# Transformer block: modulated norm, gated attention, pooling mixers, convolutional feed-forward

A Trainium2 kernel in Tile, and a series of changes to it. Each change is traced through the code, then its result is given.

The kernel normalises `x`, transposes it, modulates it into split high and low parts `HI` and `LO`, and computes projections as three float32r matmuls per product. Attention runs as 32 items, one per head and 256-row chunk: score biases and row minima on DVE, `exp` on Activation, transposes and value matmuls on TensorE. Between these steps `fill` emits matmuls of the remaining projections and later of the output projection, while `bg` advances generators in `urgent`, `pools` and `lazy` that load weights, evacuate results and re-split `mixed` into `HI` and `LO`. Tags with fixed slot counts share SBUF and PSUM; within `attention` the DVE and Activation orders follow emission. The rest of the output projection, the feed-forward and the final norm come afterwards.

## The inputs

The reference program's inputs, by name, type and shape:

~~~text
x: float32 [1, 1024, 1024]
c: float32 [1, 1024]
mod_w: float32 [1, 1024, 6144]
mod_b: float32 [1, 6144]
norm1_g: float32 [1, 1024]
norm2_g: float32 [1, 1024]
w_in: float32 [1, 1024, 2056]
b_f: float32 [1, 8]
pool_w: float32 [1, 4, 128, 128]
pool_scale: float32 [1, 512]
w_out: float32 [1, 1024, 1024]
ffn_up: float32 [1, 1024, 5632]
ffn_conv_w: float32 [1, 3, 5632]
ffn_conv_b: float32 [1, 5632]
ffn_down: float32 [1, 2816, 1024]
final_g: float32 [1024]
~~~

## The kernel

This version passes the check below. Parts that the changes do not touch are left out, as marked.

~~~python
from contextlib import ExitStack
import concourse.bass as bass
import concourse.tile as tile
from concourse import mybir
from concourse.masks import make_identity
from concourse._compat import with_exitstack
F32 = mybir.dt.float32
R = mybir.dt.float32r
BF16 = mybir.dt.bfloat16
AF = mybir.ActivationFunctionType
ALU = mybir.AluOpType
S = 1024
D = 1024
NH = 8
DH = 64
AW = 512
DFF = 2816
NF = DFF // 128
KT = D // 128
TT = S // 128
EPS = 1e-6
BIG = 1e30
WINS = (2, 4, 8, 16)
ZORD = ('q1', 'k1', 'q2', 'k2', 'u2', 'q3', 'k3', 'u1', 'u0')
NB = (1, 1, 1)
PY = 1
XL = 0
X0 = 1
FW = (2, 1)
NB2 = (1, 2, 2)
NB2_AT = 24
WW = 1
SPLITS = (7, 6, 0, 1, 2)
ENG = {mybir.EngineType.DVE, mybir.EngineType.Activation}
QUOTA = [18, 24, 27, 27, 6, 9, 15, 18, 6, 9, 15, 18, 12, 15, 21, 24, 12, 15, 21, 24, 9, 12, 18, 21, 9, 12, 15, 21, 9, 15, 18, 21]
WARM = (16, 80, 15, 15, 10)
NV = 6
LOJ = 7
SPLIT_AT = 27
WO_AT = 27
WOL = {22: 0, 24: 1, 25: 2}
@with_exitstack
def kernel_body(
    ctx: ExitStack,
    tc: tile.TileContext,
    x, c, mod_w, mod_b, norm1_g, norm2_g, w_in, b_f, pool_w, pool_scale,
    w_out, ffn_up, ffn_conv_w, ffn_conv_b, ffn_down, final_g, out,
):
    nc = tc.nc
    x = x[0]
    out = out[0]
    mod_w, mod_b, w_in, w_out = mod_w[0], mod_b[0], w_in[0], w_out[0]
    ffn_up, ffn_conv_w, ffn_conv_b, ffn_down = ffn_up[0], ffn_conv_w[0], ffn_conv_b[0], ffn_down[0]
    norm1_g, norm2_g, pool_w, pool_scale, b_f = norm1_g[0], norm2_g[0], pool_w[0], pool_scale[0], b_f[0]
    cp = ctx.enter_context(tc.tile_pool(name="cp", bufs=1))
    sb = ctx.enter_context(tc.tile_pool(name="sb", bufs=1))
    ps_ctx = ExitStack()
    ps = {"a": ps_ctx.enter_context(tc.tile_pool(name="psa", bufs=1, space=bass.MemoryType.PSUM))}
    dr = ctx.enter_context(tc.tile_pool(name="dr", bufs=1, space=bass.MemoryType.DRAM))
    def T(tag, shape, dt, name, bufs):
        return sb.tile(shape, dt, tag=tag, name=name, bufs=bufs)
    def Tv(name, shape=(128, 1024), dt=R):
        return T("v", list(shape), dt, name, 8)
    def Tqk(name, shape=(128, 1024), dt=R):
        return T("qk", list(shape), dt, name, 9)
    def Tp(name, shape=(128, 1024), dt=F32):
        return T("p", list(shape), dt, name, 5)
    def Tpt(name, shape=(128, 512), dt=R):
        return T("pt", list(shape), dt, name, 4)
    def Tfb(name):
        return T("fb", [128, 1024], F32, name, 2)
    def Tmx(name, shape=(128, 1024), dt=F32):
        return T("mx", list(shape), dt, name, 8)
    def Twr(name, shape=(128, 512), dt=F32):
        return T("wr", list(shape), dt, name, 3)
    def Tw(name, shape=(128, 512)):
        return T("w", list(shape), R, name, 6)
    def Ts(name, w, dt=F32):
        return T("sm", [128, 8], dt, name, 16)[:, 0:w]
    def S2(name):
        return ps["b"].tile([128, 1024], F32, tag="s2", name=name, bufs=2)
    def B1(name):
        if "b" in ps:
            return ps["b"].tile([128, 512], F32, tag="b1", name=name, bufs=4)
        return ps["a"].tile([128, 512], F32, tag="a1", name=name, bufs=8)
    def f(ap):
        return ap.bitcast(F32)
    mm = nc.tensor.matmul
    ident = cp.tile([128, 128], F32, name="ident")
    make_identity(nc, ident)
    ones = cp.tile([128, 128], F32, name="ones")
    nc.gpsimd.memset(ones, 1.0)
    tri = cp.tile([128, 128], F32, name="tri")
    nc.gpsimd.affine_select(out=tri, in_=ones, pattern=[[1, 128]], base=0, channel_multiplier=-1,
                            compare_op=ALU.is_ge, fill=0.0)
    identb = cp.tile([128, 128], BF16, name="identb")
    nc.vector.tensor_copy(out=identb, in_=ident)
    maskb = cp.tile([128, 128], BF16, name="maskb")
    nc.gpsimd.memset(maskb, 0.0)
    nc.gpsimd.affine_select(out=maskb, in_=maskb, pattern=[[-1, 128]], base=0, channel_multiplier=1,
                            compare_op=ALU.is_ge, fill=BIG)
    ET = mybir.EngineType
    order = ExitStack()
# ... lines 104 to 112 left out
    HIb = sb.tile([128, KT, S], R, tag="hi", name="HIb", bufs=1)
    LOb = sb.tile([128, KT, S], R, tag="lo", name="LOb", bufs=1)
    HI = [HIb[:, k, :] for k in range(KT)]
    LO = [LOb[:, k, :] for k in range(KT)]
    xt = {}
    def load_x(t):
        xt[t] = Tmx(f"x{t}")
        nc.sync.dma_start(out=xt[t], in_=x[t * 128:(t + 1) * 128, :])
    UCOL = 3 * AW + NH
# ... lines 122 to 124 left out
    def su_load(i, hf):
        raw = su_raw[i, hf] = Twr(f"sur{i}", (128, 4, 128))
        nc.sync.dma_start(out=raw, in_=w_in[hf * 512:(hf + 1) * 512, su_cols[i]:su_cols[i] + 128]
                          .rearrange("(k p) c -> p k c", p=128))
    def su_split(i, hf, eng):
        raw = su_raw[i, hf]
        h, l = su_w[i]
        h, l = h[:, hf * 4:hf * 4 + 4, :], l[:, hf * 4:hf * 4 + 4, :]
        nc.scalar.copy(out=h, in_=raw)
        eng.tensor_sub(out=l, in0=raw, in1=f(h))
    modv = mod_w.rearrange("(k p) (g j b) -> g j p k b", p=128, g=6, b=128)
    mst = {}
    def load_mod_d(j):
        st = []
        for hf in range(2):
            m = (Tqk if j < 4 else Tmx)("mst", (128, 4, 2, 128), F32)
            for g in range(2):
                nc.sync.dma_start(out=m[:, :, g, :], in_=modv[g, j][:, hf * 4:hf * 4 + 4, :])
            st.append(m)
        mst[j] = st
    wv_raw = {}
    wf_raw = cp.tile([128, KT, 8], F32, name="wf_raw")
    def load_wv(vh):
        r = []
        for hf in range(2):
            m = Tp("wvr", (128, 4, 256))
            nc.sync.dma_start(out=m, in_=w_in[hf * 512:(hf + 1) * 512, 2 * AW + vh * 256:2 * AW + vh * 256 + 256]
                              .rearrange("(k p) c -> p k c", p=128))
            r.append(m)
        wv_raw[vh] = r
# ... lines 155 to 161 left out
    def warm(n):
        w = B1("warm")
        for _ in range(n):
            mm(w[:, 0:128], lhsT=identb, rhs=identb, start=True, stop=True)
    warm(WARM[0])
    colA = cp.tile([128, 64], F32, name="colA")
# ... lines 168 to 171 left out
    cact = cp.tile([128, 9, 3], F32, name="cact")
# ... lines 173 to 182 left out
    def rstd_a(ss, name, w=1):
        a = Ts(name + "a", w)
        y = Ts(name + "y", w)
        nc.vector.tensor_scalar(out=a, in0=ss, scalar1=1.0 / D, scalar2=EPS, op0=ALU.mult, op1=ALU.add)
        nc.scalar.activation(out=y, in_=a, func=AF.Sqrt)
        return a, y
    def rstd_b(a, y, name, w=1):
        t = Ts(name + "t", w)
        nc.vector.reciprocal(out=y, in_=y)
        nc.vector.tensor_mul(out=t, in0=y, in1=y)
        nc.vector.scalar_tensor_tensor(out=t, in0=t, scalar=-0.5, in1=a, op0=ALU.mult, op1=ALU.mult)
        nc.vector.scalar_tensor_tensor(out=y, in0=t, scalar=1.5, in1=y, op0=ALU.add, op1=ALU.mult)
        return y
    def rstd_of(ss, name, w=1):
        return rstd_b(*rstd_a(ss, name, w), name, w)
    nps = {}
    sst = {}
    def norm_sq(t):
        if t % 2 == 0:
            sst[t // 2] = Ts("ss", 2)
        junk = Tfb("junk")
        nc.scalar.activation(out=junk, in_=xt[t], func=AF.Square, accum_out=sst[t // 2][:, t % 2:t % 2 + 1])
    def norm_scale(t):
        a, y = rs[t // 2]
        rstd_b(a, y, "n1", 2)
        nc.vector.tensor_scalar(out=xt[t], in0=xt[t], scalar1=y[:, 0:1], scalar2=None, op0=ALU.mult)
        nc.gpsimd.tensor_scalar(out=xt[t + 1], in0=xt[t + 1], scalar1=y[:, 1:2], scalar2=1.0,
                                op0=ALU.mult, op1=ALU.mult)
    def norm_T(t, gs=range(4)):
        for g in gs:
            tp = nps[t, g] = B1("tp")
            for q in range(4):
                j, i = g * 2 + q // 2, q % 2
                nc.tensor.transpose(tp[:, q * 128:(q + 1) * 128], xt[t + i][:, j * 128:(j + 1) * 128], ident)
    xT = {}
    def norm_evac(t, g):
        for j in (2 * g, 2 * g + 1):
            if j not in xT:
                xT[j] = (Tp if j < 5 else Tv if j < 7 else Tqk)(f"xT{j}", (128, 1024), F32)
            o = xT[j][:, t * 128:(t + 2) * 128]
            i_ = nps[t, g][:, (j % 2) * 256:(j % 2) * 256 + 256]
            if g % 2 == 0 or t > 3:
                nc.scalar.copy(out=o, in_=i_)
            else:
                nc.vector.tensor_copy(out=o, in_=i_)
    A1 = cp.tile([128, 8], F32, name="A1")
    H1 = cp.tile([128, 8], F32, name="H1")
    pms, accs = {}, {}
    def mod_pe(j):
        pm = pms[j] = B1("pm")
        for g in range(2):
            for k in range(NV, KT):
                mm(pm[:, 0:2], lhsT=mst[j][1][:, k % 4, g, :], rhs=cact[:, k, 1 - g:3 - g],
                   start=g == 0 and k == NV, stop=False)
    def mod_dve(j, k0=0, k1=KT):
        if k0 == 0:
            accs[j] = Ts2("accd")
        acc = accs[j]
        for k in range(k0, k1):
            m = mst[j][k // 4][:, k % 4]
            if k == 0:
                nc.vector.tensor_scalar(out=acc, in0=m, scalar1=cact[:, 0, 1:2], scalar2=None, op0=ALU.mult)
            else:
                nc.vector.scalar_tensor_tensor(out=acc, in0=m, scalar=cact[:, k, 1:2], in1=acc,
                                               op0=ALU.mult, op1=ALU.add)
    def mod_end(j):
        fresh = j not in pms
        pm = B1("pm") if fresh else pms[j]
        for g in range(2):
            mm(pm[:, 0:2], lhsT=accs[j][:, g, :], rhs=one_z[:, 1 - g:3 - g], start=fresh and g == 0, stop=g == 1)
        nc.scalar.activation(out=A1[:, j:j + 1], in_=pm[:, 1:2], func=AF.Identity, scale=n1_col[:, j:j + 1],
                             bias=nb[:, j:j + 1])
        nc.scalar.activation(out=H1[:, j:j + 1], in_=pm[:, 0:1], func=AF.Identity, bias=mb_col[:, j:j + 1])
    def Ts2(name):
        return Tpt(name, (128, 2, 128), F32)
    def make_hT(j, ch, eng):
        sl = slice(ch * 512, (ch + 1) * 512)
        raw = xT[j][:, sl]
        t = (Tpt if j < 5 else Twr if ch == 0 else Tmx)("hf", (128, 512), F32)
        nc.scalar.activation(out=HI[j][:, sl], in_=raw, func=AF.Identity, scale=A1[:, j:j + 1], bias=H1[:, j:j + 1])
        nc.scalar.activation(out=t, in_=raw, func=AF.Identity, scale=A1[:, j:j + 1], bias=H1[:, j:j + 1])
        eng.tensor_sub(out=LO[j][:, sl], in0=t, in1=f(HI[j][:, sl]))
    def su_mm(j, ch, parts=(0, 1, 2)):
        if j == 0 and 0 in parts:
            su_ps.update({(i, ch): B1(f"psu{i}{ch}") for i in range(3)})
        for n in parts:
            w, act = ((0, HI), (0, LO), (1, HI))[n]
            for i in range(3):
                mm(su_ps[i, ch], lhsT=su_w[i][w][:, j, :], rhs=act[j][:, ch * 512:(ch + 1) * 512],
                   start=j == 0 and n == 0, stop=j == KT - 1 and n == 2)
# ... lines 273 to 298 left out
    def make_wv(vh):
        r = []
        for _ in wv_gen(vh, r):
            pass
        return r
    rs = {}
    def norm_pair(t):
        rs[t // 2] = rstd_a(sst[t // 2], "n1", 2)
# ... lines 307 to 340 left out
    for i in range(3):
        su_split(i, 0, nc.gpsimd)
    norm_T(6, (0, 1))
    norm_evac(6, 0)
# ... lines 345 to 353 left out
    su_mm(0, 0, (1, 2))
    make_hT(0, 1, nc.gpsimd)
    for i in range(3):
        su_load(i, 1)
# ... lines 358 to 363 left out
    for j in range(KT):
# ... lines 365 to 372 left out
        if j + 1 < KT:
            eng = nc.gpsimd if j + 1 < LOJ else nc.vector
            make_hT(j + 1, 0, eng)
            make_hT(j + 1, 1, eng)
        for i in {1: (0, 1), 2: (2,)}.get(j, ()):
            su_split(i, 1, nc.gpsimd)
        if j == 6:
            next(w0g, 0)
# ... lines 381 to 388 left out
    nc.sync.dma_start(out=rowsB[56:100, :], in_=ffn_conv_w[0].rearrange("(a b) -> a b", b=128))
    rowsC = Tpt("rowsC", (128, 128), F32)
    nc.sync.dma_start(out=rowsC[0:88, :], in_=ffn_conv_w[1:3].rearrange("w (a b) -> (w a) b", b=128))
    colB = cp.tile([128, 188], F32, name="colB")
    pb = B1("pb")
    nc.tensor.transpose(pb[:, 0:100], rowsB[0:100, :], ident[0:100, 0:100])
    nc.tensor.transpose(pb[:, 100:188], rowsC[0:88, :], ident[0:88, 0:88])
    nc.vector.tensor_copy(out=colB, in_=pb[:, 0:188])
    n2_col, psc_col, cb_col = colB[:, 0:8], colB[:, 8:12], colB[:, 12:56]
    cw_col = [colB[:, 56 + 44 * w:56 + 44 * (w + 1)] for w in range(3)]
    bfb = cp.tile([128, NH], F32, name="bfb")
    nc.sync.dma_start(out=bfb, in_=b_f.partition_broadcast(128))
    invc = cp.tile([128, 16], F32, name="invc")
    for i in range(16):
        nc.gpsimd.memset(invc[:, i:i + 1], 1.0 / (i + 1))
    mixed, mixed_done = {}, set()
    qk = {}
    def evac_q_gen(p, psq):
        qs = [Tqk(f"qa{p}"), Tqk(f"qb{p}")]
        lo = Tqk(f"ql{p}")
        for ch in range(2):
            sl = slice(ch * 512, (ch + 1) * 512)
            nc.scalar.activation(out=qs[1][:, sl], in_=psq(ch), func=AF.Copy, scale=-0.125)
        yield 1
        for ch in range(2):
            sl = slice(ch * 512, (ch + 1) * 512)
            nc.vector.scalar_tensor_tensor(out=lo[:, sl], in0=psq(ch), scalar=-0.125, in1=f(qs[1][:, sl]),
                                           op0=ALU.mult, op1=ALU.subtract)
        nc.sync.dma_start(out=f(qs[0][0:64, :]), in_=f(qs[1][0:64, :]))
        nc.sync.dma_start(out=f(qs[0][64:128, :]), in_=f(lo[0:64, :]))
        nc.sync.dma_start(out=f(qs[1][0:64, :]), in_=f(lo[64:128, :]))
        qk[p] = qs
        yield
    def evac_k_gen(p, psk):
        k0, k1 = [Tqk(f"k{n}{p}") for n in range(2)]
        kl = (Tmx if p in (1, 2) else Tqk)(f"kl{p}", dt=R)
        for ch in range(2):
            sl = slice(ch * 512, (ch + 1) * 512)
            nc.scalar.copy(out=k1[:, sl], in_=psk(ch))
        yield 1
        for ch in range(2):
            sl = slice(ch * 512, (ch + 1) * 512)
            nc.vector.tensor_sub(out=kl[:, sl], in0=psk(ch), in1=f(k1[:, sl]))
        nc.sync.dma_start(out=f(k0[0:64, :]), in_=f(k1[0:64, :]))
        nc.sync.dma_start(out=f(k0[64:128, :]), in_=f(k1[0:64, :]))
# ... lines 434 to 436 left out
    md = dr.tile([2, D], F32, name="md")
    A2 = cp.tile([128, 8], F32, name="A2")
    H2 = cp.tile([128, 8], F32, name="H2")
    def mod_vec_gen(g):
        acc = Tmx("macc")
        rows = []
        for k in range(KT):
            while len(rows) < min(k + 2, KT):
                m = Tmx("mrow")
                r = len(rows) * 128
                nc.sync.dma_start(out=m, in_=mod_w[r:r + 128, g * D:(g + 1) * D])
                rows.append(m)
            if k == 0:
                yield 1
            m = rows[k]
            if k == 0:
                nc.vector.tensor_scalar(out=acc, in0=m, scalar1=cact[:, 0, 1:2], scalar2=None, op0=ALU.mult)
            else:
                nc.vector.scalar_tensor_tensor(out=acc, in0=m, scalar=cact[:, k, 1:2], in1=acc,
                                               op0=ALU.mult, op1=ALU.add)
            yield 1
        yield 1
# ... lines 459 to 464 left out
        elif g == 4:
            nc.vector.scalar_tensor_tensor(out=A2, in0=pmc, scalar=1.0, in1=mb_col[:, 32:40],
                                           op0=ALU.add, op1=ALU.add)
            nc.vector.tensor_mul(out=A2, in0=A2, in1=n2_col)
        else:
            col = Ts("gcol", 8)
            nc.vector.tensor_add(out=col, in0=pmc, in1=mb_col[:, 8 * g:8 * g + 8])
# ... lines 472 to 476 left out
            nc.vector.tensor_copy(out=gr, in_=pg[0:8, 0:128])
            nc.sync.dma_start(out=md[0 if g == 2 else 1, :].rearrange("(a b) -> a b", b=128), in_=gr)
        yield 1
    def wsplit(src, c0, hf):
        raw = Twr("wraw", (128, 4, 128))
        nc.sync.dma_start(out=raw, in_=src[hf * 512:(hf + 1) * 512, c0:c0 + 128].rearrange("(k p) c -> p k c", p=128))
        h, l = Tw("wh", (128, 4, 128)), Tw("wl", (128, 4, 128))
        nc.scalar.copy(out=h, in_=raw)
        nc.gpsimd.tensor_sub(out=l, in0=raw, in1=f(h))
        return h, l
    def unit_gen(src, c0, name, res):
        t = [B1(name), B1(name)]
        yield from unit_steps(src, c0, lambda ch: t[ch])
        res(lambda ch: t[ch])
        yield
    def unit_steps(src, c0, dst):
        for hf in range(2):
            h, l = wsplit(src, c0, hf)
            for k in range(4):
                kk = hf * 4 + k
                for ch in range(2):
                    for w, act, p0, p1 in ((h, HI, True, False), (h, LO, False, False), (l, HI, False, True)):
                        mm(dst(ch), lhsT=w[:, k, :], rhs=act[kk][:, ch * 512:(ch + 1) * 512],
                           start=kk == 0 and p0, stop=kk == KT - 1 and p1)
                        if (kk, ch) != (KT - 1, 1) or not p1:
                            yield
    def unit(src, c0, name):
        s = S2(name)
        for _ in unit_steps(src, c0, lambda ch: s[:, ch * 512:(ch + 1) * 512]):
            pass
        return s
    def pool_gen(g, us):
        w = WINS[g]
        u = Tmx(f"mix{4 + g}")
        mixed[4 + g] = u
        for ch in range(2):
            nc.scalar.copy(out=u[:, ch * 512:(ch + 1) * 512], in_=us(ch))
        yield 1
        cur = u
        sh = 1
        while sh < w:
            if 2 * sh == w:
                raw = Twr("pwr", (128, 128))
                nc.sync.dma_start(out=raw, in_=pool_w[g])
            nx = Tqk("pw", dt=F32)
            nc.gpsimd.tensor_add(out=nx[:, sh:S], in0=cur[:, sh:S], in1=cur[:, 0:S - sh])
            nc.gpsimd.tensor_copy(out=nx[:, 0:sh], in_=cur[:, 0:sh])
            cur = nx
            sh *= 2
            yield 1
        nc.gpsimd.tensor_mul(out=cur[:, 0:w - 1], in0=cur[:, 0:w - 1], in1=invc[:, 0:w - 1])
        nc.gpsimd.tensor_sub(out=cur[:, 0:w - 1], in0=cur[:, 0:w - 1], in1=u[:, 0:w - 1])
        yield 1
        whl = (Tmx if g == 2 else Tqk)("pwh", (128, 256), R)
        wh, wl = whl[:, 0:128], whl[:, 128:256]
        nc.scalar.copy(out=wh, in_=raw)
        nc.gpsimd.tensor_sub(out=wl, in0=raw, in1=f(wh))
        nc.vector.scalar_tensor_tensor(out=cur[:, w - 1:S], in0=cur[:, w - 1:S], scalar=1.0 / w, in1=u[:, w - 1:S],
                                       op0=ALU.mult, op1=ALU.subtract)
        yield 1
        dh, dl = Tqk("dh"), Tqk("dl")
        nc.scalar.copy(out=dh, in_=cur)
        yield 1
        nc.vector.tensor_sub(out=dl, in0=cur, in1=f(dh))
        yield PY
        pps = [B1("pp"), B1("pp")]
        for ch in range(2):
            sl = slice(ch * 512, (ch + 1) * 512)
            pp = pps[ch]
            mm(pp, lhsT=wh, rhs=dh[:, sl], start=True, stop=False)
            mm(pp, lhsT=wh, rhs=dl[:, sl], start=False, stop=False)
            mm(pp, lhsT=wl, rhs=dh[:, sl], start=False, stop=True)
        yield 1
        for ch in range(2):
            sl = slice(ch * 512, (ch + 1) * 512)
            nc.scalar.activation(out=u[:, sl], in_=pps[ch], func=AF.Copy, scale=psc_col[:, g:g + 1])
            mixed_done.add((4 + g, ch))
        yield 1
    vt = {}
    fl = cp.tile([128, TT, NH], F32, name="fl")
    def v_gen(vh, w):
        n = 264 if vh == 0 else 256
        for t in range(TT):
            if t % 4 == 0:
                for p in (2 * vh, 2 * vh + 1):
                    vt[p, t // 4] = Tv(f"vt{p}", (128, 4, 2, 128))
            pv = B1("psv")
            for k in range(KT):
                h, l = w[k]
                ts_ = slice(t * 128, (t + 1) * 128)
                mm(pv[:, 0:n], lhsT=HI[k][:, ts_], rhs=h, start=k == 0, stop=False)
                mm(pv[:, 0:n], lhsT=HI[k][:, ts_], rhs=l, start=False, stop=False)
                mm(pv[:, 0:n], lhsT=LO[k][:, ts_], rhs=h, start=False, stop=k == KT - 1)
            for i, p in enumerate((2 * vh, 2 * vh + 1)):
                v = vt[p, t // 4]
                src = pv[:, i * 128:(i + 1) * 128].rearrange("p (a b) -> p a b", b=64)
                nc.scalar.copy(out=v[:, t % 4, :, 0:64], in_=src)
                nc.vector.tensor_sub(out=v[:, t % 4, :, 64:128], in0=src, in1=f(v[:, t % 4, :, 0:64]))
            if vh == 0:
                nc.vector.tensor_add(out=fl[:, t, :], in0=pv[:, 256:264], in1=bfb)
            yield
    def chain(*gens):
        for g in gens:
            yield from g
    def take(gen, n):
        for _ in range(n):
            if next(gen, -1) == -1:
                return
# ... lines 585 to 599 left out
    def t64(name):
        return Tpt(name, (128, TT, NH), F32)
# ... lines 602 to 605 left out
    nc.scalar.activation(out=l_, in_=u_, func=AF.Ln)
    nc.vector.scalar_tensor_tensor(out=e_, in0=u_, scalar=-1.0, in1=e_, op0=ALU.add, op1=ALU.subtract)
    nc.vector.reciprocal(out=u_, in_=u_)
    nc.vector.tensor_mul(out=e_, in0=e_, in1=u_)
# ... lines 610 to 613 left out
    lf = cp.tile([128, TT, NH], F32, name="lf")
# ... lines 615 to 619 left out
    Fc = cp.tile([128, TT, NH], F32, name="Fc")
# ... lines 621 to 631 left out
    FT = Tpt("FT", (64, 128), F32)
    nc.vector.tensor_copy(out=FT, in_=pft[0:64, 0:128])
    fd = dr.tile([TT, NH, 128], F32, name="fd")
    nc.sync.dma_start(out=fd.rearrange("a b c -> (a b) c"), in_=FT)
    class Item:
        def __init__(self, h, ch):
            self.h, self.ch = h, ch
            self.p, self.hb = h // 2, h % 2
        def begin(self):
            h, p, ch = self.h, self.p, self.ch
            self.P = []
            if ch == 0:
                if self.hb == 0:
                    mixed[p] = Tmx(f"mix{p}")
                Fb = Tfb("Fb")
                nc.sync.dma_start(out=Fb.rearrange("p (a b) -> p a b", b=128),
                                  in_=fd[:, h, :].partition_broadcast(128))
                fbs[h] = Fb
        def scores(self, b):
            i = 2 * self.ch + b
            Q, Kh, Kl = qk[self.p][self.hb], qk[self.p][2 + self.hb], qk[self.p][4]
            hs = slice(self.hb * 64, self.hb * 64 + 64)
            Fb = fbs[self.h]
            L = (i + 1) * 128
# ... lines 656 to 658 left out
            for n0 in range(0, L, 512):
# ... lines 660 to 667 left out
                nc.vector.tensor_tensor_reduce(out=pt[:, n0:n1], in0=s[:, 0:n], in1=Fb[:, n0:n1], scale=1.0,
                                               scalar=3.0e38, op0=ALU.add, op1=ALU.min, accum_out=mn)
                mns.append(mn)
            if len(mns) > 1:
                mn = Ts("mn", 1)
                nc.vector.tensor_tensor(out=mn, in0=mns[0], in1=mns[1], op=ALU.min)
            self.P.append((pt[:, 0:L], mn))
        def exp(self, b):
            pt, mn = self.P[b]
            rs = Ts("rs", 1)
            nc.scalar.activation(out=pt, in_=pt, func=AF.Exp, scale=-1.0, bias=mn, accum_out=rs)
            self.P[b] = pt, rs
        def norm(self, b):
            pt, rs = self.P[b]
            ri = Ts("ri", 1)
            nc.vector.reciprocal(out=ri, in_=rs)
            nc.gpsimd.tensor_scalar(out=pt, in0=pt, scalar1=ri, scalar2=1.0, op0=ALU.mult, op1=ALU.mult)
            self.P[b] = pt
        def trans(self, kp):
            P, diag = self.P, kp == self.ch
            tp = B1("tpp")
            for kb in range(2):
                k0 = (2 * kp + kb) * 128
                if diag and kb == 1:
                    nc.tensor.transpose(tp[:, 256:384], P[1][:, k0:k0 + 128], ident)
                else:
                    for i in range(2):
                        o = kb * 256 + i * 128
                        nc.tensor.transpose(tp[:, o:o + 128], P[i][:, k0:k0 + 128], ident)
            W = 384 if diag else 512
            ph, pl = Tpt("ph"), Tpt("pl")
            nc.scalar.copy(out=ph[:, 0:W], in_=tp[:, 0:W])
            nc.vector.tensor_sub(out=pl[:, 0:W], in0=tp[:, 0:W], in1=f(ph[:, 0:W]))
            return ph, pl
        def values(self, kp, pp, lo):
            x_ = pp[lo]
            diag = kp == self.ch
            cc = self.ch % 2
            if cc == 0 and kp == 0 and not lo:
                pvs[self.h, self.ch // 2] = B1("pv")
            pv = pvs[self.h, self.ch // 2]
            for kb in range(2):
                b = 2 * kp + kb
                V = vt[self.p, b // 4][:, b % 4, self.hb, :]
                if diag and kb == 1:
                    o = pv[:, cc * 256 + 128:cc * 256 + 256]
                    sl = slice(256, 384)
                else:
                    o = pv[:, cc * 256:cc * 256 + 256]
                    sl = slice(kb * 256, kb * 256 + 256)
                mm(o, lhsT=V, rhs=x_[:, sl], start=b == 0 and not lo, stop=bool(lo and diag and kb == 1))
        def out_gen(self):
            if self.ch % 2:
                half = self.ch // 2
                pv = pvs[self.h, half]
                tv = Tpt("tv", (64, 512), F32)
                nc.scalar.copy(out=tv, in_=pv[64:128, :])
                yield
                nc.vector.tensor_add(out=mixed[self.p][self.hb * 64:self.hb * 64 + 64, half * 512:(half + 1) * 512],
                                     in0=pv[0:64, :], in1=tv)
                if self.hb == 1:
                    mixed_done.add((self.p, half))
                yield
    fbs, pvs = {}, {}
    take(v1, 99)
    items = [Item(h, ch) for h in range(NH) for ch in range(4)]
    NI = len(items)
    urgent, pools, lazy = [], [], []
    split_done, split_started = set(), set()
    slot = [0]
    def add(tasks, gen, wait=0):
        tasks.append([gen, slot[0] + wait])
    def bg(*ns):
        slot[0] += 1
        for tasks, n in zip((urgent, pools, lazy), ns):
            for task in list(tasks):
                while n > 0 and task[1] <= slot[0]:
                    w = next(task[0], -1)
                    if w == -1:
                        tasks.remove(task)
                        break
                    n -= 1
                    task[1] = slot[0] + (w or 0)
    units = []
    for n in ZORD:
        p = int(n[1])
        c0 = {"q": p * 128, "k": AW + p * 128, "u": UCOL + p * 128}[n[0]]
        units.append((n, p, c0))
    wready = []
    def w_gen(c0, hf):
        raw = Twr("wraw", (128, 4, 128))
        nc.sync.dma_start(out=raw, in_=w_in[hf * 512:(hf + 1) * 512, c0:c0 + 128]
                          .rearrange("(k p) c -> p k c", p=128))
        yield WW
        h, l = Tw("wh", (128, 4, 128)), Tw("wl", (128, 4, 128))
        nc.scalar.copy(out=h, in_=raw)
        nc.gpsimd.tensor_sub(out=l, in0=raw, in1=f(h))
        wready.append((h, l))
        yield
    HORD = (1, 0)
    def w_next():
        for n, p, c0 in units:
            for hf in HORD:
                yield w_gen(c0, hf)
    w_it = w_next()
    def w_push():
        g = next(w_it, None)
        if g:
            add(urgent, g, next(g))
    def z_fill():
        for n, p, c0 in units:
            t = [B1("z"), B1("z")]
            for i, hf in enumerate(HORD):
                w_push()
                while not wready:
                    assert urgent
                    bg(1, 0, 0)
                h, l = wready.pop(0)
                for m in range(4):
                    k = 3 - m if hf == 1 else m
                    kk = hf * 4 + k
                    if n == units[-1][0] and m > 0 and kk_ in SPLITS:
                        split_started.add(kk_)
                        add(lazy, split_gen(kk_))
                    kk_ = kk
                    for ch in range(2):
                        for w, act, p0, p1 in ((h, HI, True, False), (h, LO, False, False), (l, HI, False, True)):
                            mm(t[ch], lhsT=w[:, k, :], rhs=act[kk][:, ch * 512:(ch + 1) * 512],
                               start=i == 0 and m == 0 and p0, stop=i == 1 and m == 3 and p1)
                            if not (i == 1 and m == 3 and ch == 1 and p1):
                                yield
            dst = lambda ch, t=t: t[ch]
            if n[0] == "u":
                g = pool_gen(p, dst)
                add(pools, g, next(g))
            else:
                urgent.insert(0, [(evac_q_gen if n[0] == "q" else evac_k_gen)(p, dst), slot[0]])
            yield
    filler = z_fill()
    quota = QUOTA
    def split_gen(m, chs=(0, 1)):
        split_started.add(m)
        while not all((m, ch) in mixed_done for ch in chs):
            yield 1
        for ch in chs:
            sl = slice(ch * 512, (ch + 1) * 512)
            nc.scalar.copy(out=HI[m][:, sl], in_=mixed[m][:, sl])
        yield 1
        for ch in chs:
            sl = slice(ch * 512, (ch + 1) * 512)
            nc.vector.tensor_sub(out=LO[m][:, sl], in0=mixed[m][:, sl], in1=f(HI[m][:, sl]))
        split_done.add(m)
        yield
    KORD = (7, 0, 1, 2, 6, 5, 4, 3)
    wo = {}
    def load_wo(dh, n, mk):
        take(load_wo_gen(dh, n, mk), 9)
    def load_wo_gen(dh, n, mk):
        ds_ = slice(dh * 512, (dh + 1) * 512)
        raws = []
        for i in range(2):
            k = KORD[2 * n + i]
            raws.append(Twr("wor"))
            nc.sync.dma_start(out=raws[i], in_=w_out[k * 128:(k + 1) * 128, ds_])
        yield 2
        h2_, l2_ = mk("woh", (128, 2, 512), R), mk("wol", (128, 2, 512), R)
        for i in range(2):
            h, l = h2_[:, i, :], l2_[:, i, :]
            nc.scalar.copy(out=h, in_=raws[i])
            nc.gpsimd.tensor_sub(out=l, in0=raws[i], in1=f(h))
            wo[dh, KORD[2 * n + i]] = (h, l)
            yield 1
    pos = {}
    def wo_gen(dh, t):
        ts_ = slice(t * 128, (t + 1) * 128)
        po = pos[dh, t] = B1("po")
        for n, k in enumerate(KORD):
            while not (k in split_done and (dh, k) in wo):
                bg(1, 1, 1)
            h, l = wo[dh, k]
            mm(po, lhsT=HI[k][:, ts_], rhs=h, start=n == 0, stop=False)
            yield
            mm(po, lhsT=HI[k][:, ts_], rhs=l, start=False, stop=False)
            yield
            mm(po, lhsT=LO[k][:, ts_], rhs=h, start=False, stop=n == KT - 1)
            yield
    wog = [wo_gen(0, t) for t in range(4)]
    def wo_fill():
        for n, gs in ((5, wog[:2]), (5, wog[2:]), (2, wog)):
            for _ in range(n):
                for g in gs:
                    for _ in range(3):
                        next(g)
                        yield
    wofill = wo_fill()
    def attention():
        for _ in range(2):
            w_push()
        bg(9, 0, 0)
        add(pools, pool3)
        add(lazy, modg)
        for n in range(2):
            items[n].begin()
            for b in range(2):
                items[n].scores(b)
            for b in range(2):
                items[n].exp(b)
            for b in range(2):
                items[n].norm(b)
        late = []
        for n, it in enumerate(items):
            nx = items[n + 2] if n + 2 < NI else None
            if n == SPLIT_AT:
                take(filler, 999)
                bg(9, 0, 0)
                for k in KORD[:-1]:
                    if k not in split_started:
                        add(lazy, split_gen(k))
                add(urgent, load_wo_gen(0, 3, Tmx))
            src = filler if n < WO_AT else wofill
            q = quota[n]
            npos = sum(FW) * (1 + it.ch)
            def fill(w):
                nonlocal q, npos
                m = min(q, -(-q * w // npos))
                take(src, m)
                q -= m
                npos -= w
            if nx:
                while len(qk.get(nx.p, ())) < 5:
                    if not urgent:
                        take(filler, 3)
                    bg(1, 0, 0)
                nx.begin()
                nx.scores(0)
            pp = it.trans(0)
            for g in late:
                take(g, 1)
            if nx and not X0:
                nx.exp(0)
            bg(*(NB if n < NB2_AT else NB2))
            if nx and X0:
                nx.exp(0)
            for kp in range(1, it.ch + 1):
                p2 = it.trans(kp)
                if kp == 1:
                    for g in late:
                        take(g, 9)
                    late = []
                    if n == NI - 2:
                        add(lazy, split_gen(3, (0,)))
                    if nx:
                        nx.norm(0)
                fill(FW[0])
                it.values(kp - 1, pp, 0)
                fill(FW[1])
                it.values(kp - 1, pp, 1)
                pp = p2
                bg(*(NB if n < NB2_AT else NB2))
            if nx:
                nx.scores(1)
                if it.ch == 0:
                    for g in late:
                        take(g, 9)
                    late = []
                    nx.norm(0)
                if not XL:
                    nx.exp(1)
            for g in late:
                take(g, 9)
            late = []
            fill(FW[0])
            it.values(it.ch, pp, 0)
            fill(FW[1])
            it.values(it.ch, pp, 1)
            if XL == 2:
                late.append(it.out_gen())
            if nx:
                late.append(norm_gen(nx))
            if XL < 2:
                late.append(it.out_gen())
            if n in WOL:
                add(urgent, load_wo_gen(0, WOL[n], Tv))
        for g in late:
            take(g, 9)
        while urgent or pools or lazy:
            bg(9, 9, 9)
    def norm_gen(it):
        if XL:
            it.exp(1)
            yield
        it.norm(1)
        yield
    with tc.manual_schedule(engines=ENG):
        attention()
    take(wofill, 999)
    take(modg, 99)
    take(split_gen(3, (1,)), 9)
    g1b = Tfb("g1b")
    nc.sync.dma_start(out=g1b, in_=md[0, :].partition_broadcast(128))
    x1 = []
    hns = {}
    def wo_finish(dh, t):
        ds_ = slice(dh * 512, (dh + 1) * 512)
        if dh == 0:
            x1.append(Tqk(f"x1{t}", (128, 1024), F32))
            nc.sync.dma_start(out=x1[t], in_=x[t * 128:(t + 1) * 128, :])
        tmp = Tpt("ot", (128, 512), F32)
        nc.vector.tensor_mul(out=tmp, in0=pos[dh, t], in1=g1b[:, ds_])
        nc.vector.tensor_add(out=x1[t][:, ds_], in0=x1[t][:, ds_], in1=tmp)
        if dh == 1:
            xn = Tp("xn")
            ss = Ts("ss2", 1)
# ... lines 981 to 984 left out
    def make_h2T(t):
        ts_ = slice(t * 128, (t + 1) * 128)
        xn = hns[t]
        hn = Tp("hn")
        for g in range(2):
# ... lines 990 to 993 left out
            for q in range(4):
                j = g * 4 + q
                o, i_ = hn[:, j * 128:(j + 1) * 128], tp[:, q * 128:(q + 1) * 128]
                if g == 0:
                    nc.scalar.activation(out=o, in_=i_, func=AF.Identity, scale=A2[:, j:j + 1], bias=H2[:, j:j + 1])
                else:
                    nc.vector.tensor_scalar(out=o, in0=i_, scalar1=A2[:, j:j + 1], scalar2=H2[:, j:j + 1],
                                            op0=ALU.mult, op1=ALU.add)
        hv = hn.rearrange("p (a b) -> p a b", b=128)
        nc.scalar.copy(out=HIb[:, :, ts_], in_=hv)
        eng = nc.gpsimd if t < 6 else nc.vector
        eng.tensor_sub(out=LOb[:, :, ts_], in0=hv, in1=f(HIb[:, :, ts_]))
    for t in range(4):
# ... lines 1007 to 1009 left out
    wo_finish(0, 4)
    load_wo(1, 0, Tmx)
    ps_ctx.close()
    ps["b"] = ctx.enter_context(tc.tile_pool(name="psb", bufs=1, space=bass.MemoryType.PSUM))
    for t in range(5, TT):
        take(wo_gen(0, t), 99)
        wo_finish(0, t)
        load_wo(1, t - 4, Tmx if t < 7 else Tv)
    for t in range(TT):
        take(wo_gen(1, t), 99)
# ... lines 1020 to 1026 left out
    def conv(s, jj, name):
        t = Tp(name)
        nc.scalar.activation(out=t, in_=s, func=AF.Identity, scale=cw_col[2][:, jj:jj + 1], bias=cb_col[:, jj:jj + 1])
        for sh, w in ((1, 1), (2, 0)):
            nc.vector.scalar_tensor_tensor(out=t[:, sh:S], in0=s[:, 0:S - sh], scalar=cw_col[w][:, jj:jj + 1],
                                           in1=t[:, sh:S], op0=ALU.mult, op1=ALU.add)
        return t
    act = {}
    def up(j):
        if j == 0:
            sg, sv = up_first()
            order.close()
        else:
            sg = unit(ffn_up, j * 128, "sg")
        tg = conv(sg, j, "tg")
# ... lines 1042 to 1045 left out
        nc.vector.tensor_mul(out=tv, in0=tv, in1=tg)
        ah, al = Tmx("ah", dt=R), Tmx("al", dt=R)
        nc.scalar.copy(out=ah, in_=tv)
        nc.vector.tensor_sub(out=al, in0=tv, in1=f(ah))
# ... lines 1050 to 1075 left out
    def load_wd(j):
        h, l = Tv("wdh"), Tv("wdl")
        for dh in range(2):
            ds_ = slice(dh * 512, (dh + 1) * 512)
            raw = Twr("wdr")
            nc.sync.dma_start(out=raw, in_=ffn_down[j * 128:(j + 1) * 128, ds_])
            nc.gpsimd.tensor_mul(out=raw, in0=raw, in1=g2b[:, ds_])
            nc.scalar.copy(out=h[:, ds_], in_=raw)
            nc.gpsimd.tensor_sub(out=l[:, ds_], in0=raw, in1=f(h[:, ds_]))
        wd[j] = (h, l)
# ... lines 1086 to 1108 left out
    def finish(t):
        o, ss = fin[t]
        st = Ts("st3", 1)
        nc.vector.tensor_add(out=st, in0=ss[:, 0:1], in1=ss[:, 1:2])
        y = rstd_of(st, "n3")
        for dh in range(2):
            ds_ = slice(dh * 512, (dh + 1) * 512)
            nc.vector.scalar_tensor_tensor(out=o[:, ds_], in0=x1[t][:, ds_], scalar=y, in1=fgb[:, ds_],
                                           op0=ALU.mult, op1=ALU.mult)
            nc.sync.dma_start(out=out[t * 128:(t + 1) * 128, ds_], in_=o[:, ds_])
    G = 2
# ... lines 1120 to 1131 left out
_INS = ['x', 'c', 'mod_w', 'mod_b', 'norm1_g', 'norm2_g', 'w_in', 'b_f', 'pool_w', 'pool_scale', 'w_out',
        'ffn_up', 'ffn_conv_w', 'ffn_conv_b', 'ffn_down', 'final_g']
_OUTS = [((1, S, D), 'float32')]
def kernel(**inputs):
# ... lines 1136 to 1142 left out
    for name in _INS:
        a = _np.ascontiguousarray(inputs[name])
        arrays[f"in_{name}_dram"] = a
        args.append(nc.dram_tensor(f"in_{name}_dram", a.shape, _mybir.dt.from_np(a.dtype), kind="ExternalInput").ap())
    for i, (shape, dtype) in enumerate(_OUTS):
        dt = _mybir.dt.from_np(_np.dtype(dtype))
        args.append(nc.dram_tensor(f"out_{i}_dram", shape, dt, kind="ExternalOutput").ap())
# ... lines 1150 to 1155 left out
~~~

## The check

Each version is built for the chip and then run in the instruction-level simulator with its race detector on. The run must end, and the outputs must be finite and agree with the reference within bounds. A version can fail by a data race (a PSUM bank conflict among them), a semaphore race, a deadlock, NaN or inf, wrong values, a read of memory that it has not written, or a refusal by the build. The simulator fills memory that was never written with NaN and refuses most reads of bytes that still belong to an earlier tile. Tile gives a tile its slot at its first write; tiles of one tag take their slots in the order in which the code first writes them, while other ready work may be reordered; a deadlock over slots is found when the kernel is built.

## Change 1, to the kernel above

~~~diff
--- before.py
+++ after.py
@@ -24,15 +24,12 @@
 ZORD = ('q1', 'k1', 'q2', 'k2', 'u2', 'q3', 'k3', 'u1', 'u0')
 NB = (1, 1, 1)
 PY = 1
-XL = 0
-X0 = 1
-FW = (2, 1)
 NB2 = (1, 2, 2)
 NB2_AT = 24
 WW = 1
 SPLITS = (7, 6, 0, 1, 2)
 ENG = {mybir.EngineType.DVE, mybir.EngineType.Activation}
-QUOTA = [18, 24, 27, 27, 6, 9, 15, 18, 6, 9, 15, 18, 12, 15, 21, 24, 12, 15, 21, 24, 9, 12, 18, 21, 9, 12, 15, 21, 9, 15, 18, 21]
+QUOTA = [3 * q for q in [6, 8, 9, 9] + [2, 3, 5, 6] * 2 + [4, 5, 7, 8] * 2 + [3, 4, 6, 7, 3, 4, 5] + [7, 3, 5, 6, 7]]
 WARM = (16, 80, 15, 15, 10)
 NV = 6
 LOJ = 7
@@ -401,7 +398,7 @@
     invc = cp.tile([128, 16], F32, name="invc")
     for i in range(16):
         nc.gpsimd.memset(invc[:, i:i + 1], 1.0 / (i + 1))
-    mixed, mixed_done = {}, set()
+    mixed = {}
     qk = {}
     def evac_q_gen(p, psq):
         qs = [Tqk(f"qa{p}"), Tqk(f"qb{p}")]
@@ -527,7 +524,7 @@
         nc.gpsimd.tensor_mul(out=cur[:, 0:w - 1], in0=cur[:, 0:w - 1], in1=invc[:, 0:w - 1])
         nc.gpsimd.tensor_sub(out=cur[:, 0:w - 1], in0=cur[:, 0:w - 1], in1=u[:, 0:w - 1])
         yield 1
-        whl = (Tmx if g == 2 else Tqk)("pwh", (128, 256), R)
+        whl = Twr("pwh", (128, 256), R)
         wh, wl = whl[:, 0:128], whl[:, 128:256]
         nc.scalar.copy(out=wh, in_=raw)
         nc.gpsimd.tensor_sub(out=wl, in0=raw, in1=f(wh))
@@ -550,7 +547,6 @@
         for ch in range(2):
             sl = slice(ch * 512, (ch + 1) * 512)
             nc.scalar.activation(out=u[:, sl], in_=pps[ch], func=AF.Copy, scale=psc_col[:, g:g + 1])
-            mixed_done.add((4 + g, ch))
         yield 1
     vt = {}
     fl = cp.tile([128, TT, NH], F32, name="fl")
@@ -725,8 +721,6 @@
                 yield
                 nc.vector.tensor_add(out=mixed[self.p][self.hb * 64:self.hb * 64 + 64, half * 512:(half + 1) * 512],
                                      in0=pv[0:64, :], in1=tv)
-                if self.hb == 1:
-                    mixed_done.add((self.p, half))
                 yield
     fbs, pvs = {}, {}
     take(v1, 99)
@@ -780,6 +774,7 @@
             for i, hf in enumerate(HORD):
                 w_push()
                 while not wready:
+                    print("WLATE", n)
                     assert urgent
                     bg(1, 0, 0)
                 h, l = wready.pop(0)
@@ -807,8 +802,6 @@
     quota = QUOTA
     def split_gen(m, chs=(0, 1)):
         split_started.add(m)
-        while not all((m, ch) in mixed_done for ch in chs):
-            yield 1
         for ch in chs:
             sl = slice(ch * 512, (ch + 1) * 512)
             nc.scalar.copy(out=HI[m][:, sl], in_=mixed[m][:, sl])
@@ -843,6 +836,7 @@
         po = pos[dh, t] = B1("po")
         for n, k in enumerate(KORD):
             while not (k in split_done and (dh, k) in wo):
+                print("SLATE", t, k, len(pools), len(lazy))
                 bg(1, 1, 1)
             h, l = wo[dh, k]
             mm(po, lhsT=HI[k][:, ts_], rhs=h, start=n == 0, stop=False)
@@ -886,7 +880,7 @@
                 add(urgent, load_wo_gen(0, 3, Tmx))
             src = filler if n < WO_AT else wofill
             q = quota[n]
-            npos = sum(FW) * (1 + it.ch)
+            npos = 3 + 3 * it.ch
             def fill(w):
                 nonlocal q, npos
                 m = min(q, -(-q * w // npos))
@@ -896,6 +890,7 @@
             if nx:
                 while len(qk.get(nx.p, ())) < 5:
                     if not urgent:
+                        print("LATE", n)
                         take(filler, 3)
                     bg(1, 0, 0)
                 nx.begin()
@@ -903,11 +898,9 @@
             pp = it.trans(0)
             for g in late:
                 take(g, 1)
-            if nx and not X0:
+            if nx:
                 nx.exp(0)
             bg(*(NB if n < NB2_AT else NB2))
-            if nx and X0:
-                nx.exp(0)
             for kp in range(1, it.ch + 1):
                 p2 = it.trans(kp)
                 if kp == 1:
@@ -918,9 +911,9 @@
                         add(lazy, split_gen(3, (0,)))
                     if nx:
                         nx.norm(0)
-                fill(FW[0])
+                fill(2)
                 it.values(kp - 1, pp, 0)
-                fill(FW[1])
+                fill(1)
                 it.values(kp - 1, pp, 1)
                 pp = p2
                 bg(*(NB if n < NB2_AT else NB2))
@@ -931,31 +924,24 @@
                         take(g, 9)
                     late = []
                     nx.norm(0)
-                if not XL:
-                    nx.exp(1)
+                nx.exp(1)
             for g in late:
                 take(g, 9)
             late = []
-            fill(FW[0])
+            fill(2)
             it.values(it.ch, pp, 0)
-            fill(FW[1])
+            fill(1)
             it.values(it.ch, pp, 1)
-            if XL == 2:
-                late.append(it.out_gen())
             if nx:
                 late.append(norm_gen(nx))
-            if XL < 2:
-                late.append(it.out_gen())
+            late.append(it.out_gen())
             if n in WOL:
                 add(urgent, load_wo_gen(0, WOL[n], Tv))
         for g in late:
             take(g, 9)
-        while urgent or pools or lazy:
-            bg(9, 9, 9)
+        bg(99, 99, 99)
+        bg(99, 99, 99)
     def norm_gen(it):
-        if XL:
-            it.exp(1)
-            yield
         it.norm(1)
         yield
     with tc.manual_schedule(engines=ENG):
~~~

The change drops the scheduling constants and `mixed_done`, puts `pwh` in the `wr` tag, emits `nx.exp(0)` before `bg`, and ends `attention` with two `bg(99, 99, 99)` calls. Two things are to be checked: whether every `mixed[m]` half is final in program order before `split_gen` copies it, and whether `pwh`, `pwr` and the other `wr` tiles obtain their three slots without a waiting cycle.

`u0`, the ninth unit of 48 yields, ends as the quotas of items 0–26 reach 432. Its `pool_gen` then needs seven more steps before `u` is final. Item 27 queues `split_gen(4)`, whose `mixed_done` test is gone, so no guard stops it copying raw `u`. That second fault shows only in values; the slots are met first, at build.

`u1` ends at yield 384, in item 23 (375 precede it). Its `pool_gen`, with `w` 4, loads `pwr` in that item's fourth `bg` and reaches `whl = Twr("pwh", (128, 256), R)` in item 25's first. `WOL[24]` has put `load_wo_gen(0, 1, Tv)` in `urgent`, served before `pools`; its first step loads two `wor`. All 3 `wr` slots are taken.

The copy into `wh` waits for a slot. `pwr` is held until `nc.gpsimd.tensor_sub(out=wl, in0=raw, in1=f(wh))`, which needs that copy. Each `wor` is held at least until its own `nc.scalar.copy`, emitted later and therefore behind the blocked copy in Activation's fixed order. The circle closes; attention stalls, and `g1b` gets no `fb` slot.

Verdict: it deadlocks.

Result: the version deadlocked.

~~~text
DeadlockException: Deadlock detected!
Tile g1b_4616 (needed by I-4617, InstDMACopy from kernel.py::953) is waiting for a slot of tag 'fb' of pool 'sb' (bufs=2); all of that tag's slots are held by Fb_3694, Fb_4064.
Tile pwh_4006 (needed by I-4007, InstTensorCopy from kernel.py::529) is waiting for a slot of tag 'wr' of pool 'sb' (bufs=3); all of that tag's slots are held by pwr_3883, wor_4002, wor_4004.
If the tiles on a line above must be live at the same time, raise bufs= for their tag or give some of them another tag.
  line 1136, in kernel: with _tile.TileContext(nc, schedule_with_timeline_sim=True) as tc:
~~~

## Change 2, to the kernel above

~~~diff
--- before.py
+++ after.py
@@ -896,6 +896,7 @@
             if nx:
                 while len(qk.get(nx.p, ())) < 5:
                     if not urgent:
+                        print("LATE", n)
                         take(filler, 3)
                     bg(1, 0, 0)
                 nx.begin()
@@ -903,11 +904,9 @@
             pp = it.trans(0)
             for g in late:
                 take(g, 1)
-            if nx and not X0:
+            if nx:
                 nx.exp(0)
             bg(*(NB if n < NB2_AT else NB2))
-            if nx and X0:
-                nx.exp(0)
             for kp in range(1, it.ch + 1):
                 p2 = it.trans(kp)
                 if kp == 1:
@@ -918,9 +917,9 @@
                         add(lazy, split_gen(3, (0,)))
                     if nx:
                         nx.norm(0)
-                fill(FW[0])
+                fill(2)
                 it.values(kp - 1, pp, 0)
-                fill(FW[1])
+                fill(1)
                 it.values(kp - 1, pp, 1)
                 pp = p2
                 bg(*(NB if n < NB2_AT else NB2))
~~~

The change emits `nx.exp(0)` before the `bg` call instead of after it, writes the `FW` weights as literals inside the `kp` loop, and adds a print. Two things are to be checked: whether the fixed Activation and DVE order with `exp(0)` ahead of the background steps contains no waiting cycle, and whether the `fill` weights in each item still sum to `npos`.

`exp(0)` is one Activation instruction: it works in place on `pt`, reads `mn` and writes `rs`. `nx.scores(0)` produces `pt` and `mn` and is emitted before `it.trans(0)`, so before the `bg` call in either position. Its only new tile is `rs`, in tag `sm` with 16 slots. The two `rs` tiles of the preceding item already have their readers emitted: `norm(0)` in the previous iteration, `norm(1)` by the `take(g, 1)` just above (for `n` 0, both before the loop). Thus `exp(0)` waits only on instructions ahead of it. The background steps now behind it on Activation write nothing it reads. Among those printed, the one that frees PSUM through Activation alone is the last step of `pool_gen`; even with its two `pp`, four `z` or `po` and one `pv` held, `scores(0)` still finds the eighth `a1` slot, so no circle closes. `nx.norm(0)` still follows it, at `kp == 1` or, for `ch` 0, after `nx.scores(1)`.

`FW` is `(2, 1)`, so `npos` starts at 3 × (1 + `it.ch`). The loop makes `it.ch` trips and subtracts 2 + 1 in each; the tail subtracts `FW[0]` and `FW[1]`, another 3. For `ch` 3 that is 9 + 3 = 12. The last `fill` divides by 1 and takes all of `q`. The print reads the loop index `n`.

Verdict: it passes the check.

Result: the version passed the check.

## Change 3, to the kernel above

~~~diff
--- before.py
+++ after.py
@@ -931,31 +931,24 @@
                         take(g, 9)
                     late = []
                     nx.norm(0)
-                if not XL:
-                    nx.exp(1)
+                nx.exp(1)
             for g in late:
                 take(g, 9)
             late = []
-            fill(FW[0])
+            fill(2)
             it.values(it.ch, pp, 0)
-            fill(FW[1])
+            fill(1)
             it.values(it.ch, pp, 1)
-            if XL == 2:
-                late.append(it.out_gen())
             if nx:
                 late.append(norm_gen(nx))
-            if XL < 2:
-                late.append(it.out_gen())
+            late.append(it.out_gen())
             if n in WOL:
                 add(urgent, load_wo_gen(0, WOL[n], Tv))
         for g in late:
             take(g, 9)
-        while urgent or pools or lazy:
-            bg(9, 9, 9)
+        bg(99, 99, 99)
+        bg(99, 99, 99)
     def norm_gen(it):
-        if XL:
-            it.exp(1)
-            yield
         it.norm(1)
         yield
     with tc.manual_schedule(engines=ENG):
~~~

The change replaces the loop that drains `urgent`, `pools` and `lazy` with two `bg(99, 99, 99)` calls, and removes the `XL` branches and `FW` lookups around the item's tail. Two things are to be checked: whether every task left unfinished after those calls completes before its results are read, and whether each item's `exp(1)`, `norm_gen` and `out_gen` keep their required order.

`wo_gen` emits a matmul for `k` only once `k in split_done and (dh, k) in wo`. `wo_fill` yields 30 + 30 + 24 = 84 times, and the quotas of items 27–31 are 21 + 9 + 15 + 18 + 21 = 84. So before the two calls, all four `wog` have passed that test for the first seven of `KORD`. Those splits, and the pools they await through `mixed_done`, are finished. `load_wo_gen(0, 3, Tmx)` has at most `k` = 3 left, one step. `split_gen(3, (0,))` was queued in item 30 after item 29's `out_gen` added `(3, 0)`; it needs one call for the copy and, after `yield 1`, one for the subtraction. Two calls suffice. `take(modg, 99)` runs whatever `modg` has left before `g1b` reads `md`.

`XL` is 0, so the deleted branches chose exactly the kept lines. `nx.exp(1)` follows `nx.scores(1)`; `norm_gen(nx)` joins `late` afterwards and runs `norm(1)` at the next item's `take(g, 1)`. `out_gen` is appended after both final `values` calls, behind `norm_gen`. The literals 2 and 1 equal `FW`.

Verdict: it passes the check.

Result: the version passed the check.
